# A change to a kernel

A Trainium2 kernel in raw Bass. Each change is traced through the code before it is run; then its result is given, and at the end why.

## The inputs

From the reference program:

~~~python
D_MODEL = 1024
BATCH = 1
SEQ = 512
DEPTH = 1
N_META = 16
BLOCK_Q = 128
A_HEADS = 8
A_HEAD_DIM = 64
A_WIDTH = A_HEADS * A_HEAD_DIM
IDX_HEADS = 8
IDX_DIM = 64
TOPK_MAX = 256
B_HEADS = 8
B_NOPE = 64
B_ROPE = 32
B_V = 64
B_WIDTH = B_HEADS * B_V
Q_LORA = 256
KV_LORA = 128
ROPE_THETA = 10000.0
REL_BUCKETS = 32
REL_MAX_DIST = 128
D_MIX = A_WIDTH + B_WIDTH
IN_SPLITS = (
    A_WIDTH,
    A_WIDTH,
    A_WIDTH,
    A_WIDTH,
    IDX_HEADS * IDX_DIM,
    IDX_DIM,
    IDX_HEADS,
    Q_LORA,
    KV_LORA,
    B_ROPE,
    B_WIDTH,
)
D_IN = sum(IN_SPLITS)
IN_OFFSETS = tuple(int(v) for v in np.cumsum(IN_SPLITS)[:-1])
ALPHA = (2.0 * DEPTH) ** 0.25
BETA = (8.0 * DEPTH) ** -0.25
LN_EPS = 1e-5
RMS_EPS = 1e-6
NEG = float(np.finfo(np.float32).min)
kernel_name = "hymba_dsa_mla_deepnorm"
_drawn_inputs = setup_inputs
def setup_inputs(seed: int = 0) -> dict:
    key = jax.random.key(seed)
    ks = jax.random.split(key, 16)
    f32 = jnp.float32
    nrm = lambda k, shape: jax.random.normal(k, shape, dtype=f32)
    return {
        "x": nrm(ks[0], (BATCH, SEQ, D_MODEL)),
        "meta_tokens": nrm(ks[1], (N_META, D_MODEL)),
        "ln_emb_g": 1.0 + 0.02 * nrm(ks[2], (D_MODEL,)),
        "ln_emb_b": 0.02 * nrm(ks[3], (D_MODEL,)),
        "w_in": nrm(ks[4], (DEPTH, D_MODEL, D_IN)) * D_MODEL ** -0.5,
        "w_uq": nrm(ks[5], (DEPTH, Q_LORA, B_HEADS * (B_NOPE + B_ROPE))) * Q_LORA ** -0.5,
        "q_norm_g": 1.0 + 0.02 * nrm(ks[6], (DEPTH, Q_LORA)),
        "w_ukv": nrm(ks[7], (DEPTH, KV_LORA, B_HEADS * (B_NOPE + B_V))) * KV_LORA ** -0.5,
        "kv_norm_g": 1.0 + 0.02 * nrm(ks[8], (DEPTH, KV_LORA)),
        "rel_bias": 0.2 * nrm(ks[9], (REL_BUCKETS, A_HEADS)),
        "w_out": nrm(ks[10], (DEPTH, D_MIX, D_MODEL)) * (D_MIX ** -0.5) * BETA,
        "ln_post_g": 1.0 + 0.02 * nrm(ks[11], (DEPTH, D_MODEL)),
        "ln_post_b": 0.02 * nrm(ks[12], (DEPTH, D_MODEL)),
    }
def setup_inputs(seed=0):
    import zlib
    import numpy as np
    out = dict(_drawn_inputs(seed))
    spreads = {}
    factors = {'ln_emb_g': 2.732,
     'ln_emb_b': 2.824,
     'q_norm_g': 8.0,
     'kv_norm_g': 8.0,
     'rel_bias': 8.0,
     'ln_post_g': 2.829,
     'ln_post_b': 2.887}
    for name, (base, spread) in spreads.items():
        noise = np.random.default_rng([zlib.crc32(name.encode()), seed]).standard_normal(out[name].shape)
        drawn = base * np.exp(spread * noise) if base else spread * noise
        out[name] = __import__('jax').numpy.asarray(drawn.astype(out[name].dtype))
    for name, factor in factors.items():
        out[name] = (out[name] * factor).astype(out[name].dtype)
    return out
~~~

## The kernel

This version passes the check below. Parts that the changes do not touch are left out, as marked.

~~~python
import math
from contextlib import ExitStack
import concourse.bass as bass
import concourse.mybir as mybir
import numpy as np
F32 = mybir.dt.float32
F32R = mybir.dt.float32r
BF16 = mybir.dt.bfloat16
ALU = mybir.AluOpType
ACT = mybir.ActivationFunctionType
AX_X = mybir.AxisListType.X
P = 128
D = 1024
DC = D // P
META = 16
NQ = 512
T = META + NQ
QT = NQ // P
TILES = [(4, META), (0, P), (1, P), (2, P), (3, P)]
HEADS = 8
HD = 64
PAIRS = HEADS // 2
ROPE = 32
QL = 256
KVL = 128
TOPK = 128
PICKED = TOPK - META
ROUNDS = PICKED // 8
SWAP = [*range(16, 32), *range(16)]
BUCKETS = 32
ALPHA = 2.0 ** 0.25
LN_EPS = 1e-5
RMS_EPS = 1e-6
SCALE_A = HD ** -0.5
SCALE_B = (HD + ROPE) ** -0.5
SCALE_W = HEADS ** -0.5
MASKED = float(2.0 ** 100)
FUTURE = -1e38
TAKEN = -3.4e38
QA, KA, VA, GA, QI, KI, WI, CQ, CKV, KPE, GB = 0, 512, 1024, 1536, 2048, 2560, 2624, 2632, 2888, 3016, 3048
CHUNKS = [(128 * j, min(128, T - 128 * j)) for j in range(5)]
KEYS = [r if j < QT else 2 * r for j, (t0, r) in enumerate(CHUNKS)]
NK = [META + 128 * (i + 1) for i in range(QT)]
POFF = [0, 144, 416, 816]
PW = 1344
SOFF = [800, 0, 1024, 272]
UNITS = [[3, 1, 0], [2]]
CO = [0, 512, 912, 1184, 1328]
IOFF = [896, 1024, 512, 0]
IW = 1280
VECW = 656
RING = 4
RAW = 3
BLOCKS = [("cq", 0), ("cq", 1), ("ckv", 0), ("kk", 0), ("qi", 0), ("qi", 1), ("gate", 0), ("gate", 1), ("qi", 2),
# ... lines 55 to 59 left out
EXTRA = [("out", 4), ("out", 5)]
NB = {b: n for n, b in enumerate(BLOCKS)}
UPQ = [(("uv", 0), 4), (("uqk", 2), 0), (("uqk", 2), 2), (("uqk", 2), 4)]
UPK = [(("uv", 0), 6), (("uv", 0), 7), (("uqk", 2), 6), (("uqk", 2), 7)]
SLOT, PREV = [], []
# ... lines 65 to 70 left out
    SLOT.append(_pos % RING)
    PREV.append(_owner.get(_pos % RING))
    _owner[_pos % RING] = len(SLOT) - 1
    _pos += 1
LOW_BY_DVE = [b in (("out", 0), ("out", 2), ("out", 4)) for b in BLOCKS]
FIRST_BLOCKS = 2
DIRECT = (0,)
HIGH_AT = [sum(2 if n in DIRECT else 1 for n in range(u + 1)) for u in range(DC)]
def last_reader(b):
    kind, n = BLOCKS[b]
    return {"ckv": ("ckv", 0, 1), "kk": ("kk", 0, 1),
            "uqpe": ("qpe", 1, 0), "uv": ("kn", 1, 1), "uqk": ("kn", 3, 1), "va": ("va", n // 2, 4),
            "ka": ("ka", n, 1), "out": ("out", n, 3)}.get(kind, (kind, n, 0))
def schedule():
    order, loaded = [], [0]
    def need(block, extra=0):
        while loaded[0] < len(BLOCKS) and (loaded[0] <= NB[block] or extra):
            prev = PREV[loaded[0]]
            if (prev is not None and ("J",) + last_reader(prev) not in order
                    or BLOCKS[loaded[0]] in EXTRA and ("S", 2 * HEADS - 1) not in order):
                assert loaded[0] > NB[block], (block, BLOCKS[prev])
                break
            extra -= loaded[0] > NB[block]
            order.append(("W", loaded[0]))
            loaded[0] += 1
    def job(kind, n=0, m=0, extra=1):
        block = {"cq": ("cq", 1), "ckv": ("ckv", 0), "kk": ("kk", 0), "qpe": ("uqpe", 0), "uv": ("uv", 0),
                 "qn": UPQ[n % PAIRS][0], "kn": UPK[n % PAIRS][0], "va": ("va", 2 * n + 1)}.get(kind, (kind, n))
        need(block)
        order.append(("J", kind, n, m))
        need(block, extra)
# ... lines 102 to 121 left out
    def pick(count):
        for _ in range(min(count, len(halves))):
            order.append(("TOPK", *halves.pop(0)))
# ... lines 125 to 218 left out
    for half in range(2):
# ... lines 220 to 236 left out
ORDER = schedule()
JOBS = [s[1:] for s in ORDER if s[0] == "J"]
NJ = {j: n for n, j in enumerate(JOBS)}
LAST_PIECES = [(0, 448), (448, 832), (832, D)]
TAIL = min(n for n, j in enumerate(JOBS) if j[0] == "out" and j[1] >= 4)
FRONT = range(NJ["uv", 0, 0], NJ["va", 0, 0] + 1)
def bank_of(j):
    if j in FRONT:
        n = (0, 2, 3, 1)[(j - FRONT[0]) % 4]
        return n if n >= 2 else (FRONT[0] + n) % 2
    if j >= TAIL:
        n = (j - TAIL) % 4
        return n if n >= 2 else (TAIL + n) % 2
    return j % 2
BANK = [bank_of(j) for j in range(len(JOBS))]
PRIOR = [max([i for i in range(j) if BANK[i] == BANK[j]], default=None) for j in range(len(JOBS))]
EMPTY = {"cq": (1, 0), "ckv": (1, 0), "kk": (4, 2), "qi": (1, 1), "gate": (1, 0), "qpe": (0, 2), "uv": (1, 0),
         "qn": (1, 1), "kn": (1, 1), "va": (1, 0), "qa": (2, 2), "ka": (4, 4), "out": (0, 1), "tq": (2, 0)}
BY_ACT, BY_DVE = [0], [0]
# ... lines 256 to 258 left out
BLOCK_OF = {"cq": lambda n, m: [("cq", 0), ("cq", 1)], "ckv": lambda n, m: [("ckv", 0)],
# ... lines 260 to 262 left out
MIXED = [s[1] for s in ORDER if s[0] == "MIX"]
LAST_JOB = [NJ[last_reader(_b)] for _b in range(len(BLOCKS))]
LAST_IN_JOB = max(n for n, j in enumerate(JOBS) if j[0] not in ("out", "tq"))
DROP_ROUNDS = (P - PICKED) // 8
TOPK_HALF = [lambda r: (3,), lambda r: (0, 1, 2) if r < DROP_ROUNDS else (1, 2)]
def topk_count(r, half):
    return 2 * sum(len(TOPK_HALF[half](n)) for n in range(r))
def build(nc, x, meta, ln_emb_g, ln_emb_b, rel_bias, ln_post_g, ln_post_b, weights, gains, onehot, cos_t,
          sin_t, out):
    vec_dram = nc.dram_tensor("bias_vector", (HEADS, VECW), F32, kind="Internal").ap()
    bias_dram = nc.dram_tensor("bias_by_distance", (HEADS, P, VECW), F32, kind="Internal").ap()
    ctx = ExitStack()
    with ctx:
        def sb(name, shape, dt=F32, into=None):
            return (into or ctx).enter_context(nc.sbuf_tensor(name, shape, dt))
        def sem(name):
            return ctx.enter_context(nc.semaphore(name))
        res = sb("res", [P, QT, D])
        hh = sb("hh", [P, DC, T], F32R)
        hl = sb("hl", [P, DC, T], F32R)
        raw = sb("raw", [P, RAW, DC, P])
        wh = sb("wh", [P, DC, RING * P], F32R)
# ... lines 285 to 305 left out
        mv = sb("mv", [P, 5, 2])
        rstd = sb("rstd", [P, 5])
# ... lines 308 to 313 left out
        gcol, bcol = gain[:, 0:DC], gain[:, DC:2 * DC]
# ... lines 315 to 334 left out
        bias = sb("bias", [P, 4, T], into=sparse)
# ... lines 336 to 352 left out
        ps_s = ctx.enter_context(nc.psum_tensor("ps_s", [P, 1536], F32))
        ps_t = ctx.enter_context(nc.psum_tensor("ps_t", [P, 1024], F32))
        ps_o = ctx.enter_context(nc.psum_tensor("ps_o", [P, 512], F32))
        ps_j = ctx.enter_context(nc.psum_tensor("ps_j", [P, 2, 512], F32))
        x_in = [sem(f"x_in{t}") for t in range(5)]
        par_in = sem("par_in")
# ... lines 359 to 361 left out
        raw_in = [sem(f"raw_in{s}") for s in range(RAW)]
# ... lines 363 to 368 left out
        made = sem("made")
        w_low = sem("w_low")
        w_low_dve = sem("w_low_dve")
        w_high = sem("w_high")
        w_high_dve = sem("w_high_dve")
        w_high_pool = sem("w_high_pool")
        xn_dve = sem("xn_dve")
        xn_act = sem("xn_act")
        first_in = [sem(f"first_in{b}") for b in range(FIRST_BLOCKS)]
        scaled = sem("scaled")
        res_done = sem("res_done")
        zeroed = sem("zeroed")
        stats = sem("stats")
        root = sem("root")
        xn_done = sem("xn_done")
        x_t = sem("x_t")
        h_aff = sem("h_aff")
        h_aff_act = sem("h_aff_act")
        h_high = sem("h_high")
# ... lines 388 to 392 left out
        meta_s = sem("meta_s")
# ... lines 394 to 437 left out
        def hbank(c):
            return (ps_s[:, 512:1024], ps_o[:, :], ps_t[:, 512:1024], ps_s[:, 1024:1536])[c % 4]
        def unit(u):
            i, a = u % 4, u // 4
            return (2 * i, 2 * i + 1), slice(META + 256 * a, META + 256 * a + 256)
        def ibank(h, u):
            w = (512, 512, 256)[u]
            if h % 2 == 0:
                return ps_s[:, 512 * u:512 * u + w]
            return ps_o[:, 0:w] if u == 2 else ps_t[:, 512 * u:512 * u + w]
        def job_bank(j):
            if BANK[j] >= 2:
                return ps_t[:, 512 * BANK[j] - 1024:512 * BANK[j] - 512]
            return ps_j[:, BANK[j], :]
        def vec_bank(n):
            return (ps_s[0:HEADS, 0:512], ps_t[0:HEADS, P:P + VECW - 512])[n]
        def mixed(low_, c):
            if c < 4:
                return (hl if low_ else hh)[:, c, 0:NQ]
            return (mbl if low_ else mbh)[:, c - 4, :]
        def cells(buf, b):
            kind = BLOCKS[b][0]
            rows = 4 if kind == "uqpe" else DC
            cols = {"kk": HD + ROPE + HEADS}.get(kind, P)
            return buf[:, 0:rows, 0:cols]
        def raw_of(b):
            return cells(raw[:, b % RAW, :, :], b)
        def ring_of(high, b):
            buf, slot = (wh if high else wl), SLOT[b]
            if slot >= RING:
                buf, slot = (wxh if high else wxl), slot - RING
            return cells(buf[:, :, slot * P:slot * P + P], b)
        def low_made(eng, b):
            eng.wait_ge(w_low, max(LOW_BY_DVE[:b + 1].count(False), FIRST_BLOCKS) + 4 - FIRST_BLOCKS)
            if any(LOW_BY_DVE[:b + 1]):
                eng.wait_ge(w_low_dve, LOW_BY_DVE[:b + 1].count(True))
        def slot_free(eng, b):
            if PREV[b] is not None:
                eng.wait_ge(job_mm, LAST_JOB[PREV[b]] + 1)
            if SLOT[b] >= RING:
                eng.wait_ge(s_min, 8 * HEADS)
        def high_made(eng, b):
            eng.wait_ge(w_high, b + 1 - FIRST_BLOCKS)
        def low_part(eng, b, done):
            high_made(eng, b)
            slot_free(eng, b)
            eng.tensor_tensor(ring_of(False, b), raw_of(b), ring_of(True, b).bitcast(F32),
                              ALU.subtract).then_inc(done, 1)
        def high_part(act, b):
            act.wait_ge(raw_in[b % RAW], 16 * (b // RAW + 1))
            slot_free(act, b)
            act.activation(ring_of(True, b), raw_of(b), ACT.Copy).then_inc(w_high, 1)
        def q_free(act, kind, n):
            if kind == "qi" and n >= 2:
                act.wait_ge(i_mm, 3 * (n - 1))
            if kind == "qa":
                act.wait_ge(i_mm, 3 * PAIRS)
                if n >= 2:
                    act.wait_ge(s_mm, 2 * (HEADS + 2 * n - 2))
        def k_free(act, n):
            if n:
                act.wait_ge(s_mm, 2 * (HEADS + 2 * n))
            else:
                act.wait_ge(s_mm, 2 * HEADS)
                act.wait_ge(job_mm, NJ["kn", PAIRS - 1, 1] + 1)
                act.wait_ge(rope_t, 2)
                act.wait_ge(low_dve, 3)
                act.wait_ge(kp, 5)
                act.wait_ge(qpe_in, 32 * PAIRS)
        block = ctx.enter_context(nc.Block())
        @block.sync
        def _(sp):
            sp.dma_start(x_meta, meta).then_inc(x_in[4], 16)
            def tile_in(t):
                sp.dma_start(res[:, t, :], x[0, t * P:(t + 1) * P, :]).then_inc(x_in[t], 16)
            tile_in(0)
            tile_in(1)
            sp.dma_start(gain[:, :], gains).then_inc(par_in, 16)
            sp.dma_start(rb[:, :], rel_bias).then_inc(par_in, 16)
            sp.dma_start(oh_sb, onehot).then_inc(oh_in, 16)
            tile_in(2)
            for half in range(2):
                c = slice(4 * half, 4 * half + 4)
                for b in range(FIRST_BLOCKS):
                    sp.dma_start(raw[:, b, c, :], weights[b, :, c, :]).then_inc(raw_in[b] if half else first_in[b], 16)
            tile_in(3)
            for b in range(FIRST_BLOCKS, len(BLOCKS)):
                if b >= RAW:
                    low_made(sp, b - RAW)
                sp.dma_start(raw_of(b), cells(weights[b], b)).then_inc(raw_in[b % RAW], 16)
                if b == 5:
                    sp.dma_start(cos_sb[:, :], cos_t).then_inc(tab_in, 16)
                    sp.dma_start(sin_sb[:, :], sin_t).then_inc(tab_in, 16)
                if b == 3:
                    sp.wait_ge(x_t, 1)
                    sp.dma_start(emb_g, ln_emb_g.partition_broadcast(P)).then_inc(emb_in, 16)
                    sp.dma_start(emb_b, ln_emb_b.partition_broadcast(P)).then_inc(emb_in, 16)
# ... lines 535 to 537 left out
            for t in range(QT - 1):
                sp.wait_ge(y_pool, t + 1)
                sp.dma_start(out[0, t * P:(t + 1) * P, :], res[:, t, :]).then_inc(y_out, 16)
            for n in (0, 2):
                a, b = LAST_PIECES[n]
                sp.wait_ge(y_done, n + 1)
                sp.dma_start(out[0, NQ - P:NQ, a:b], res[:, QT - 1, a:b]).then_inc(y_out, 16)
            sp.wait_ge(y_out, 16 * (QT + 2))
        @block.gpsimd
        def _(pool):
# ... lines 548 to 560 left out
            pool.affine_select(out=ci[:, NQ - P:NQ], in_=ci[:, NQ - P:NQ], compare_op=ALU.is_ge, fill=FUTURE,
                               base=0, pattern=[[-1, P]], channel_multiplier=1).then_inc(made, 1)
            for i in range(QT):
                last = mask[:, POFF[i] + NK[i] - 144:POFF[i] + NK[i]]
                pool.affine_select(out=last, in_=last, compare_op=ALU.is_ge, fill=MASKED, base=META,
                                   pattern=[[-1, 144]], channel_multiplier=1).then_inc(made, 1)
            def first_high(n):
                pool.wait_ge(raw_in[0] if n else first_in[0], 16)
                c = slice(4 * n, 4 * n + 4)
                pool.tensor_copy(wh[:, c, 0:P], raw[:, 0, c, :]).then_inc(w_high_pool, 1)
            first_high(0)
            first_high(1)
            for n in range(4):
                c = slice(2 * n, 2 * n + 2)
                pool.wait_ge(w_high_pool, n // 2 + 1)
                pool.wait_ge(w_high_dve, n // 2 + 1)
                pool.tensor_tensor(wl[:, c, 0:2 * P].rearrange("p c (b n) -> p b c n", b=2), raw[:, 0:2, c, :],
                                   wh[:, c, 0:2 * P].rearrange("p c (b n) -> p b c n", b=2).bitcast(F32),
                                   ALU.subtract).then_inc(w_low, 1)
            for stage, *arg in ORDER:
                if stage == "W":
                    if arg[0] > 1 and not LOW_BY_DVE[arg[0]]:
                        low_part(pool, arg[0], w_low)
                elif stage == "RES":
                    t = arg[0] // 2
                    pool.wait_ge(emb_in, 32)
                    pool.wait_ge(x_t, DC + 1)
                    if arg[0] % 2 == 0:
                        pool.tensor_tensor(res[:, t, :], res[:, t, :], emb_g, ALU.mult).then_inc(res_done, 1)
                    else:
                        pool.wait_ge(res_done, 2 * t + 1)
                        pool.tensor_tensor(res[:, t, :], res[:, t, :], emb_b, ALU.add).then_inc(res_done, 1)
                elif stage == "KPE":
                    k0, k1 = k_b[HD:HD + ROPE, 0, :], k_b[HD:HD + ROPE, 1, :]
# ... lines 595 to 597 left out
                    pool.wait_ge(tab_in, 32)
                    pool.tensor_tensor(k1, k1, cos_sb[HD:HD + ROPE, :], ALU.mult).then_inc(kp, 1)
                    pool.tensor_tensor(k0, k0, sin_sb[HD:HD + ROPE, :], ALU.mult).then_inc(kp, 1)
                    pool.wait_ge(kp, 3)
                    pool.tensor_tensor(k0, k0, k1, ALU.add).then_inc(kp, 1)
                    pool.wait_ge(kp, 4)
                    pool.tensor_copy(k1, k0).then_inc(kp, 1)
# ... lines 605 to 637 left out
                elif stage == "LNC" and arg[0] == QT - 2:
# ... lines 639 to 641 left out
                    pool.wait_ge(xn_done, t + 1)
                    pool.tensor_tensor(y, y, post_b, ALU.add).then_inc(y_pool, 1)
                elif stage == "LNC" and arg[0] < QT - 1:
                    t = arg[0]
                    y = res[:, t, :]
                    pool.wait_ge(post_in, 32)
                    pool.wait_ge(xn_done, t + 1)
                    pool.tensor_tensor(y, y, post_g, ALU.mult).then_inc(ln_pool, 1)
                    pool.wait_ge(ln_pool, t + 1)
                    pool.tensor_tensor(y, y, post_b, ALU.add).then_inc(y_pool, 1)
        @block.scalar
        def _(act):
            def spread_bias(h):
                src = bass.AP(bias_dram.tensor, h * P * VECW, [[VECW - 1, P], [1, T]])
                if h >= 4:
                    act.wait_ge(folded, QT * (h - 3))
                act.dma_start(bias[:, h % 4, :], src).then_inc(bias_in[h], 16)
            def deviation(n):
                t, r = TILES[n]
                act.wait_ge(stats, n + 1)
                act.activation(rstd[0:r, t:t + 1], mv[0:r, t, 1:2], ACT.Sqrt, bias=eps_ln[0:r, 0:1]).then_inc(root, 1)
            def normal(n, need):
                t, r = TILES[n]
                src = x_meta if t == 4 else res[:, t, :]
                act.wait_ge(shift, need)
                act.activation(src, src, ACT.Identity, bias=nmr[0:r, t:t + 1],
                               scale=rstd[0:r, t:t + 1]).then_inc(xn_act, 1)
            def high(u):
                chunks, s = unit(u)
                act.wait_ge(x_t, u + 2)
                for n, c in enumerate(chunks):
                    half = hbank(u)[:, 256 * n:256 * n + 256]
                    if u in DIRECT:
                        act.activation(hh[:, c, s], half, ACT.Identity, bias=bcol[:, c:c + 1],
                                       scale=gcol[:, c:c + 1]).then_inc(h_high, 1)
                    else:
                        act.activation(half, half, ACT.Identity, bias=bcol[:, c:c + 1],
                                       scale=gcol[:, c:c + 1]).then_inc(h_aff_act, 1)
                if u not in DIRECT:
                    act.wait_ge(h_aff_act, 2 * sum(n not in DIRECT for n in range(u + 1)))
                    act.activation(hh[:, chunks[0]:chunks[1] + 1, s], hbank(u).rearrange("p (c n) -> p c n", c=2),
                                   ACT.Copy).then_inc(h_high, 1)
            deviation(0)
            normal(0, 2)
            deviation(1)
            normal(1, 4)
            deviation(2)
            act.wait_ge(par_in, 32)
            high(0)
            deviation(3)
            high(1)
            high(2)
            deviation(4)
            high(3)
            high(4)
            high_part(act, 2)
            high(5)
            high(6)
            high(7)
            for stage, *arg in ORDER:
                if stage == "W":
                    if arg[0] >= 3:
                        high_part(act, arg[0])
                elif stage == "J":
                    kind, n, m = arg
# ... lines 707 to 710 left out
                    if kind == "cq":
                        act.activation(cq_t[:, n, :], bank, ACT.Copy).then_inc(job_act, 1)
                        act.wait_ge(job_act, BY_ACT[j + 1])
                        act.activation(cqh[:, n, :], cq_t[:, n, :], ACT.Square).then_inc(sq_high, 1)
                    elif kind == "ckv":
                        s = slice(264 * m, 264 * m + 264)
                        act.activation(ckv_t[:, s], bank[:, 0:264], ACT.Copy).then_inc(job_act, 1)
                        act.wait_ge(job_act, BY_ACT[j + 1])
                        act.activation(ckh[:, s], ckv_t[:, s], ACT.Square).then_inc(sq_high, 1)
                    elif kind == "kk":
                        for v in range(2):
                            act.activation(ki[HD * v:HD * v + HD, 0, 264 * m:264 * m + 264], bank[0:HD, 0:264],
                                           ACT.Copy).then_inc(job_act, 1)
                        act.activation(k_b[HD:HD + ROPE, 1, 264 * m:264 * m + 264], bank[HD:HD + ROPE, 0:264],
                                       ACT.Copy).then_inc(job_act, 1)
                        a, b = (META, 0) if m == 0 else (0, 264 - META)
                        act.activation(wit[:, b:b + 264 - a], bank[HD + ROPE:HD + ROPE + HEADS, a:264],
                                       ACT.Copy).then_inc(job_act, 1)
                    elif kind == "qi":
                        q_free(act, kind, n)
# ... lines 731 to 763 left out
                    elif kind == "tq":
                        k = n % 2
                        act.activation(pt[:, k, CO[2] + META:CO[2] + META + 256], bank[:, 0:256],
                                       ACT.Copy).then_inc(job_act, 1)
                        act.activation(pt[:, k, CO[3] + META:CO[3] + META + P], bank[:, 256:384],
                                       ACT.Copy).then_inc(job_act, 1)
                    elif kind == "ka":
                        k_free(act, n)
                        for e in range(2):
                            for v in range(2):
                                act.activation(ks[HD * v:HD * v + HD, e, v, 264 * m:264 * m + 264],
                                               bank[HD * e:HD * e + HD, 0:264], ACT.Copy).then_inc(job_act, 1)
                elif stage == "QPE":
                    n = arg[0]
# ... lines 778 to 789 left out
                    act.wait_ge(kp, 5)
                    act.wait_ge(qpe_in, 32 * PAIRS)
                    for h in range(3):
                        spread_bias(h)
                elif stage == "VEC":
                    act.wait_ge(vec_mm, 2)
                    for n in range(2):
                        w = (512, VECW - 512)[n]
                        act.activation(vec_sb[:, 512 * n:512 * n + w], vec_bank(n), ACT.Copy, scale=-1.0).then_inc(vec_cp, 1)
                    act.wait_ge(vec_cp, 2)
                    act.dma_start(vec_dram, vec_sb).then_inc(vec_out, 16)
                elif stage == "SS" and arg[0] == 0:
                    act.wait_ge(ss_mm, 1)
                    act.activation(rq, ps_s[:, 0:NQ], ACT.Sqrt, bias=eps_rms[:, 0:1], scale=1.0 / QL).then_inc(root, 1)
                elif stage == "SS":
                    act.wait_ge(ss_mm, 2)
                    for m in range(2):
                        act.activation(rkv[:, 264 * m:264 * m + 264], ps_s[:, 512 + 512 * m:776 + 512 * m], ACT.Sqrt,
                                       bias=eps_rms[:, 0:1], scale=1.0 / KVL).then_inc(root, 1)
                elif stage == "CAST" and arg[0] == 0:
                    for c in range(2):
                        act.wait_ge(normed, c + 1)
                        act.activation(cqh[:, c, :], cq_t[:, c, :], ACT.Copy).then_inc(low_act, 1)
                elif stage == "CAST":
                    act.wait_ge(normed, 3)
                    act.activation(ckh[:, :], ckv_t, ACT.Copy).then_inc(low_act, 1)
                elif stage == "WI":
                    act.wait_ge(wi_mm, 1)
                    act.activation(wi[:, :, :], ps_o[:, 0:QT * HEADS].rearrange("p (t h) -> p t h", t=QT),
                                   ACT.Copy, scale=SCALE_W).then_inc(wi_cp, 1)
                elif stage == "I":
                    h = arg[0]
# ... lines 822 to 854 left out
                elif stage == "LNB":
# ... lines 856 to 862 left out
                    if t == QT - 2:
                        act.wait_ge(centred, 2)
                        act.wait_ge(shift, 7 + 2 * t + 1)
                        y = res[:, t, :]
                        act.activation(y, y, ACT.Identity, scale=rstd[:, t:t + 1]).then_inc(xn_done, 1)
                    elif t < QT - 2:
                        act.wait_ge(shift, 7 + 2 * t + 2)
                        y = res[:, t, :]
                        act.activation(y, y, ACT.Identity, bias=nmr[:, t:t + 1], scale=rstd[:, t:t + 1]).then_inc(xn_done, 1)
        @block.vector
        def _(dve):
            dve.memset(eps_ln[:, :], LN_EPS).then_inc(eps, 1)
            dve.memset(eps_rms[:, :], RMS_EPS).then_inc(eps, 1)
            dve.wait_ge(eps, 2)
            def stat(n, half):
                t, r = TILES[n]
                src = x_meta if t == 4 else res[:, t, :]
                if half == 0:
                    dve.wait_ge(x_in[t], 16)
                dve.bn_stats(st[0:r, t, half, :], src[0:r, 512 * half:512 * half + 512]).then_inc(bn_s, 1)
                if half == 1:
                    dve.wait_ge(bn_s, 2 * n + 2)
                    dve.bn_aggr(mv[0:r, t, :], st[0:r, t, :, :].rearrange("p a b -> p (a b)")).then_inc(stats, 1)
            def inverse(n, done):
                t, r = TILES[n]
                dve.wait_ge(root, n + 1)
                dve.reciprocal(rstd[0:r, t:t + 1], rstd[0:r, t:t + 1]).then_inc(shift, 1)
                dve.wait_ge(shift, done)
                if n < 2:
                    dve.scalar_tensor_tensor(out=nmr[0:r, t:t + 1], in0=mv[0:r, t, 0:1], scalar=-1.0,
                                             in1=rstd[0:r, t:t + 1], op0=ALU.mult, op1=ALU.mult).then_inc(shift, 1)
                else:
                    dve.tensor_scalar(res[:, t, :], res[:, t, :], mv[:, t, 0:1], rstd[:, t:t + 1], ALU.subtract,
                                      ALU.mult).then_inc(xn_dve, 1)
            def first_high(n):
                dve.wait_ge(raw_in[1] if n else first_in[1], 16)
                c = slice(4 * n, 4 * n + 4)
                dve.tensor_copy(wh[:, c, P:2 * P], raw[:, 1, c, :]).then_inc(w_high_dve, 1)
            def low(u):
                chunks, s = unit(u)
                dve.wait_ge(h_high, HIGH_AT[u])
                if u in DIRECT:
                    for n, c in enumerate(chunks):
                        half = hbank(u)[:, 256 * n:256 * n + 256]
                        dve.tensor_scalar(half, half, gcol[:, c:c + 1], bcol[:, c:c + 1], ALU.mult,
                                          ALU.add).then_inc(h_aff, 1)
                    dve.wait_ge(h_aff, 2 * sum(n in DIRECT for n in range(u + 1)))
                c = slice(chunks[0], chunks[1] + 1)
                dve.tensor_tensor(hl[:, c, s], hbank(u).rearrange("p (c n) -> p c n", c=2), hh[:, c, s].bitcast(F32),
                                  ALU.subtract).then_inc(h_low, 1)
            stat(0, 0)
            stat(0, 1)
            stat(1, 0)
            inverse(0, 1)
            stat(1, 1)
            stat(2, 0)
            inverse(1, 3)
            stat(2, 1)
            stat(3, 0)
            inverse(2, 5)
            first_high(0)
            stat(3, 1)
            first_high(1)
            dve.wait_ge(par_in, 32)
            low(0)
            stat(4, 0)
            stat(4, 1)
            inverse(3, 6)
            low(1)
            inverse(4, 7)
            low(2)
            low(3)
            mt = iw[:, 1024:1024 + P].rearrange("p (c n) -> p c n", c=DC)
            pm = ps_t[:, 0:P].rearrange("p (c n) -> p c n", c=DC)
            dve.wait_ge(x_t, 1)
            dve.tensor_tensor(mt, pm, gcol[:, :].unsqueeze(2).broadcast_to((P, DC, META)), ALU.mult).then_inc(meta_s, 1)
            dve.wait_ge(meta_s, 1)
            dve.tensor_tensor(mt, mt, bcol[:, :].unsqueeze(2).broadcast_to((P, DC, META)), ALU.add).then_inc(meta_s, 1)
            dve.wait_ge(meta_s, 2)
            dve.tensor_copy(hh[:, :, 0:META], mt).then_inc(meta_s, 1)
            dve.wait_ge(meta_s, 3)
            dve.tensor_tensor(hl[:, :, 0:META], mt, hh[:, :, 0:META].bitcast(F32), ALU.subtract).then_inc(meta_s, 1)
            for u in range(4, DC):
                low(u)
            for buf, x, count in ((hh, 0, h_high), (hl, META, h_low)):
                dve.wait_ge(count, HIGH_AT[-1] if x == 0 else DC)
                dve.tensor_copy(ht[:, :, x:x + META], buf[:, :, T - META:T]).then_inc(tails, 1)
            for stage, *arg in ORDER:
                if stage == "W":
                    if LOW_BY_DVE[arg[0]]:
                        low_part(dve, arg[0], w_low_dve)
                elif stage == "J":
# ... lines 955 to 959 left out
                    if kind == "cq":
                        dve.wait_ge(job_act, BY_ACT[j + 1])
                        dve.tensor_tensor(cq_sq[:, n, :], cq_t[:, n, :], cq_t[:, n, :], ALU.mult).then_inc(squared, 1)
                        dve.wait_ge(squared, 2 * n + 1)
                        dve.wait_ge(sq_high, n + 1)
                        dve.tensor_tensor(cql[:, n, :], cq_sq[:, n, :], cqh[:, n, :].bitcast(F32),
                                          ALU.subtract).then_inc(squared, 1)
                    elif kind == "ckv":
                        s = slice(264 * m, 264 * m + 264)
                        dve.wait_ge(job_act, BY_ACT[j + 1])
                        dve.tensor_tensor(ckv_sq[:, s], ckv_t[:, s], ckv_t[:, s], ALU.mult).then_inc(squared, 1)
                        dve.wait_ge(squared, 4 + 2 * m + 1)
                        dve.wait_ge(sq_high, 2 + m + 1)
                        dve.tensor_tensor(ckl[:, s], ckv_sq[:, s], ckh[:, s].bitcast(F32),
                                          ALU.subtract).then_inc(squared, 1)
                    elif kind == "kk":
                        dve.wait_ge(job_act, BY_ACT[j] + 2)
# ... lines 977 to 1190 left out
                elif stage == "LNB":
# ... lines 1192 to 1206 left out
                    for a, b in LAST_PIECES:
                        y = res[:, t, a:b]
                        dve.scalar_tensor_tensor(out=y, in0=y, scalar=rstd[:, t:t + 1], in1=post_b[:, a:b],
                                                 op0=ALU.mult, op1=ALU.add).then_inc(y_done, 1)
        @block.tensor
        def _(pe):
            def busy(count):
                for _ in range(count):
                    pe.transpose(ps_j[:, 1, 0:P], ident[:, :], ident[:, :])
# ... lines 1216 to 1218 left out
            for c in range(DC):
                last = pe.transpose(ps_t[:, c * META:(c + 1) * META], x_meta[:, c * P:(c + 1) * P],
                                    ident[0:META, 0:META])
            last.then_inc(x_t, 1)
            pe.wait_ge(oh_in, 16)
            pe.wait_ge(par_in, 32)
            for n, (a, b) in enumerate([(0, 512), (512, VECW)]):
                pe.matmul(vec_bank(n), rb[:, :], oh_sb[:, a:b], start=True, stop=True).then_inc(vec_mm, 1)
            def spread(u):
                chunks, s = unit(u)
                if u >= 4:
                    pe.wait_ge(h_low, u - 3)
                for n, c in enumerate(chunks):
                    for k in range(2):
                        a = 256 * n + P * k
                        last = pe.transpose(hbank(u)[:, a:a + P], res[:, 2 * (u // 4) + k, c * P:(c + 1) * P], ident[:, :])
                last.then_inc(x_t, 1)
            def high(u):
                chunks, s = unit(u)
                a = 256 * (u // 4)
                pe.wait_ge(w_high_pool, u % 4 // 2 + 1)
                pe.wait_ge(w_high_dve, u % 4 // 2 + 1)
                for n, c in enumerate(chunks):
                    pe.wait_ge(h_high, HIGH_AT[u] - int(u in DIRECT and n == 0))
                    for k in range(2):
                        pe.matmul(ps_j[:, k, a:a + 256], wh[:, c, k * P:k * P + P], hh[:, c, s], start=c == 0, stop=False,
                                  skip_group_check=True)
                pe.wait_ge(w_low, u % 4 + 1)
                for c in chunks:
                    for k in range(2):
                        pe.matmul(ps_j[:, k, a:a + 256], wl[:, c, k * P:k * P + P], hh[:, c, s], start=False, stop=False,
                                  skip_group_check=True)
            def low(u):
                chunks, s = unit(u)
                a = 256 * (u // 4)
                pe.wait_ge(h_low, u + 1)
                for k in range(2):
                    for c in chunks:
                        last = pe.matmul(ps_j[:, k, a:a + 256], wh[:, c, k * P:k * P + P], hl[:, c, s], start=False,
                                         stop=c == DC - 1, skip_group_check=True)
                    if u == DC - 1:
                        last.then_inc(job_mm, 1)
            pe.wait_ge(xn_act, 2)
            pe.wait_ge(xn_dve, 1)
            spread(0)
            spread(1)
            spread(2)
            spread(3)
            high(0)
            high(1)
            low(0)
            high(2)
            low(1)
            high(3)
            pe.wait_ge(xn_dve, 3)
            spread(4)
            low(2)
            low(3)
            spread(5)
            high(4)
            spread(6)
            high(5)
            low(4)
            spread(7)
            high(6)
            low(5)
            high(7)
            low(6)
            low(7)
            pe.wait_ge(meta_s, 4)
            def passes(dst, weights, states, rows, flip=False, ready=None, part=(True, True)):
                (wa, wb), (ha, hb) = weights, states
                n, count = 0, 3 * len(rows)
                for r in rows:
                    if ready:
                        ready(r)
                    for w, h in ((wa, ha), (wa, hb), (wb, ha)):
                        a, b = (h(r), w(r)) if flip else (w(r), h(r))
                        last = pe.matmul(dst, a, b, start=n == 0 and part[0], stop=n == count - 1 and part[1])
                        n += 1
                return last
            def both(high, low_, f):
                return (lambda r: f(high, r)), (lambda r: f(low_, r))
            def output_part(n, m, start, end):
                high, low_, s = wh, wl, SLOT[NB["out", n]] * P
                if s >= RING * P:
                    high, low_, s = wxh, wxl, s - RING * P
                base = 4 if n < 4 else 0
                def ready(i):
                    pe.wait_ge(mix_h, MIXED.index(base + i) + 1)
                    pe.wait_ge(mix_l, MIXED.index(base + i) + 1 + int(base == 0 and i >= 2))
                dst = job_bank(NJ["out", n, m])[:, 0:256].rearrange("p (a n) -> p a n", a=2)
                return passes(dst, both(high, low_, lambda x, i: x[:, 2 * i:2 * i + 2, s:s + P]),
                              both(False, True, lambda x, i: mixed(x, base + i)[:, m * P:m * P + P]), range(start, end),
                              flip=True, ready=ready if n in (0, 4, 5) and m == 0 else None, part=(start == 0, end == 4))
            def bank_free(j):
                if PRIOR[j] is None and BANK[j] >= 2:
                    pe.wait_ge(i_add, 4 * HEADS)
                elif BANK[j] >= 2 and j >= TAIL > PRIOR[j]:
                    pe.wait_ge(t_act, 2 * HEADS)
                    pe.wait_ge(t_dve, 2 * HEADS)
                elif PRIOR[j] is not None:
                    pe.wait_ge(job_act, BY_ACT[PRIOR[j] + 1])
                    if BY_DVE[PRIOR[j] + 1]:
                        pe.wait_ge(job_dve, BY_DVE[PRIOR[j] + 1])
# ... lines 1324 to 1551 left out
def tables():
    half = BUCKETS // 2
    k = np.arange(VECW)
    dist = np.maximum(np.where(k <= T, NK[-1] - P - k, NK[-1] - P + VECW - k), 0)
    far = half + (np.log(np.maximum(dist, 1).astype(np.float32) / np.float32(half))
                  / np.float32(math.log(128 / half)) * np.float32(BUCKETS - half)).astype(np.int32)
    bucket = np.where(dist < half, dist, np.minimum(far, BUCKETS - 1))
    onehot = (np.arange(BUCKETS)[:, None] == bucket[None, :]).astype(np.float32)
    freq = np.float32(10000.0) ** (-np.arange(0, ROPE, 2, dtype=np.float32) / np.float32(ROPE))
    ang = np.arange(T, dtype=np.float32)[None, :] * freq.astype(np.float32)[:, None]
    cos, sin = np.cos(ang), np.sin(ang)
    return onehot, np.tile(np.concatenate([cos, cos]), (4, 1)), np.tile(np.concatenate([-sin, sin]), (4, 1))
NAMES = ["x", "meta_tokens", "ln_emb_g", "ln_emb_b", "rel_bias", "ln_post_g", "ln_post_b"]
def kernel(**inputs):
# ... lines 1566 to 1575 left out
    args = [nc.dram_tensor(n, a.shape, mybir.dt.from_np(a.dtype), kind="ExternalInput").ap()
            for n, a in arrays.items()]
    out = nc.dram_tensor("out", (1, NQ, D), F32, kind="ExternalOutput").ap()
# ... lines 1579 to 1582 left out
~~~

## The check

Each version is built for the chip and then run in the instruction-level simulator with its race detector on. The run must end, and the outputs must be finite and agree with the reference within bounds. A version can fail by a data race, a semaphore race, a deadlock, NaN or inf, wrong values, a read of memory that it has not written, or a refusal by the build. The simulator fills memory that was never written with NaN and refuses most reads of bytes that still belong to an earlier tile.

## Change 1, to the kernel above

~~~diff
--- before.py
+++ after.py
@@ -74,8 +74,8 @@
     _pos += 1
 LOW_BY_DVE = [b in (("out", 0), ("out", 2), ("out", 4)) for b in BLOCKS]
 FIRST_BLOCKS = 2
-DIRECT = (0,)
-HIGH_AT = [sum(2 if n in DIRECT else 1 for n in range(u + 1)) for u in range(DC)]
+SHARED = (0, 4, 5, 6, 7)
+GAINS = [sum(1 if n in SHARED else 2 for n in range(u + 1)) for u in range(DC)]
 def last_reader(b):
     kind, n = BLOCKS[b]
     return {"ckv": ("ckv", 0, 1), "kk": ("kk", 0, 1),
@@ -372,6 +372,7 @@
         w_high = sem("w_high")
         w_high_dve = sem("w_high_dve")
         w_high_pool = sem("w_high_pool")
+        w_first_act = sem("w_first_act")
         xn_dve = sem("xn_dve")
         xn_act = sem("xn_act")
         first_in = [sem(f"first_in{b}") for b in range(FIRST_BLOCKS)]
@@ -477,7 +478,10 @@
             if SLOT[b] >= RING:
                 eng.wait_ge(s_min, 8 * HEADS)
         def high_made(eng, b):
-            eng.wait_ge(w_high, b + 1 - FIRST_BLOCKS)
+            if b == FIRST_BLOCKS:
+                eng.wait_ge(w_high_pool, 3)
+            else:
+                eng.wait_ge(w_high, b - FIRST_BLOCKS)
         def low_part(eng, b, done):
             high_made(eng, b)
             slot_free(eng, b)
@@ -520,7 +524,8 @@
                 c = slice(4 * half, 4 * half + 4)
                 for b in range(FIRST_BLOCKS):
                     sp.dma_start(raw[:, b, c, :], weights[b, :, c, :]).then_inc(raw_in[b] if half else first_in[b], 16)
-            tile_in(3)
+                if half == 0:
+                    tile_in(3)
             for b in range(FIRST_BLOCKS, len(BLOCKS)):
                 if b >= RAW:
                     low_made(sp, b - RAW)
@@ -564,19 +569,23 @@
                 last = mask[:, POFF[i] + NK[i] - 144:POFF[i] + NK[i]]
                 pool.affine_select(out=last, in_=last, compare_op=ALU.is_ge, fill=MASKED, base=META,
                                    pattern=[[-1, 144]], channel_multiplier=1).then_inc(made, 1)
-            def first_high(n):
-                pool.wait_ge(raw_in[0] if n else first_in[0], 16)
-                c = slice(4 * n, 4 * n + 4)
-                pool.tensor_copy(wh[:, c, 0:P], raw[:, 0, c, :]).then_inc(w_high_pool, 1)
-            first_high(0)
-            first_high(1)
-            for n in range(4):
+            def first_low(n):
                 c = slice(2 * n, 2 * n + 2)
-                pool.wait_ge(w_high_pool, n // 2 + 1)
-                pool.wait_ge(w_high_dve, n // 2 + 1)
                 pool.tensor_tensor(wl[:, c, 0:2 * P].rearrange("p c (b n) -> p b c n", b=2), raw[:, 0:2, c, :],
                                    wh[:, c, 0:2 * P].rearrange("p c (b n) -> p b c n", b=2).bitcast(F32),
                                    ALU.subtract).then_inc(w_low, 1)
+            pool.wait_ge(w_first_act, 1)
+            pool.wait_ge(w_high_dve, 1)
+            first_low(0)
+            first_low(1)
+            for b in range(FIRST_BLOCKS):
+                pool.wait_ge(raw_in[b], 16)
+                pool.tensor_copy(wh[:, 4:8, b * P:b * P + P], raw[:, b, 4:8, :]).then_inc(w_high_pool, 1)
+            pool.wait_ge(w_high_pool, 2)
+            first_low(2)
+            first_low(3)
+            pool.wait_ge(raw_in[2], 16)
+            pool.tensor_copy(ring_of(True, 2), raw_of(2)).then_inc(w_high_pool, 1)
             for stage, *arg in ORDER:
                 if stage == "W":
                     if arg[0] > 1 and not LOW_BY_DVE[arg[0]]:
@@ -666,38 +675,40 @@
                 act.wait_ge(shift, need)
                 act.activation(src, src, ACT.Identity, bias=nmr[0:r, t:t + 1],
                                scale=rstd[0:r, t:t + 1]).then_inc(xn_act, 1)
+            def gains_of(u):
+                act.wait_ge(x_t, u + 2)
+                for n, c in enumerate(unit(u)[0][0:1 if u in SHARED else 2]):
+                    half = hbank(u)[:, 256 * n:256 * n + 256]
+                    act.activation(half, half, ACT.Identity, bias=bcol[:, c:c + 1],
+                                   scale=gcol[:, c:c + 1]).then_inc(h_aff_act, 1)
             def high(u):
                 chunks, s = unit(u)
-                act.wait_ge(x_t, u + 2)
-                for n, c in enumerate(chunks):
-                    half = hbank(u)[:, 256 * n:256 * n + 256]
-                    if u in DIRECT:
-                        act.activation(hh[:, c, s], half, ACT.Identity, bias=bcol[:, c:c + 1],
-                                       scale=gcol[:, c:c + 1]).then_inc(h_high, 1)
-                    else:
-                        act.activation(half, half, ACT.Identity, bias=bcol[:, c:c + 1],
-                                       scale=gcol[:, c:c + 1]).then_inc(h_aff_act, 1)
-                if u not in DIRECT:
-                    act.wait_ge(h_aff_act, 2 * sum(n not in DIRECT for n in range(u + 1)))
-                    act.activation(hh[:, chunks[0]:chunks[1] + 1, s], hbank(u).rearrange("p (c n) -> p c n", c=2),
-                                   ACT.Copy).then_inc(h_high, 1)
+                act.wait_ge(h_aff_act, GAINS[u])
+                if u in SHARED:
+                    act.wait_ge(h_aff, SHARED.index(u) + 1)
+                act.activation(hh[:, chunks[0]:chunks[1] + 1, s], hbank(u).rearrange("p (c n) -> p c n", c=2),
+                               ACT.Copy).then_inc(h_high, 1)
             deviation(0)
             normal(0, 2)
             deviation(1)
             normal(1, 4)
             deviation(2)
+            act.wait_ge(first_in[0], 16)
+            act.activation(wh[:, 0:4, 0:P], raw[:, 0, 0:4, :], ACT.Copy).then_inc(w_first_act, 1)
             act.wait_ge(par_in, 32)
+            gains_of(0)
             high(0)
+            gains_of(1)
             deviation(3)
             high(1)
+            gains_of(2)
+            deviation(4)
             high(2)
-            deviation(4)
+            gains_of(3)
             high(3)
-            high(4)
-            high_part(act, 2)
-            high(5)
-            high(6)
-            high(7)
+            for u in range(4, DC):
+                gains_of(u)
+                high(u)
             for stage, *arg in ORDER:
                 if stage == "W":
                     if arg[0] >= 3:
@@ -892,21 +903,17 @@
                     dve.scalar_tensor_tensor(out=nmr[0:r, t:t + 1], in0=mv[0:r, t, 0:1], scalar=-1.0,
                                              in1=rstd[0:r, t:t + 1], op0=ALU.mult, op1=ALU.mult).then_inc(shift, 1)
                 else:
-                    dve.tensor_scalar(res[:, t, :], res[:, t, :], mv[:, t, 0:1], rstd[:, t:t + 1], ALU.subtract,
-                                      ALU.mult).then_inc(xn_dve, 1)
-            def first_high(n):
-                dve.wait_ge(raw_in[1] if n else first_in[1], 16)
-                c = slice(4 * n, 4 * n + 4)
-                dve.tensor_copy(wh[:, c, P:2 * P], raw[:, 1, c, :]).then_inc(w_high_dve, 1)
+                    for x in (0, 512):
+                        part = res[:, t, x:x + 512]
+                        dve.tensor_scalar(part, part, mv[:, t, 0:1], rstd[:, t:t + 1], ALU.subtract,
+                                          ALU.mult).then_inc(xn_dve, 1)
+            def share(u):
+                dve.wait_ge(x_t, u + 2)
+                c, half = unit(u)[0][1], hbank(u)[:, 256:512]
+                dve.tensor_scalar(half, half, gcol[:, c:c + 1], bcol[:, c:c + 1], ALU.mult, ALU.add).then_inc(h_aff, 1)
             def low(u):
                 chunks, s = unit(u)
-                dve.wait_ge(h_high, HIGH_AT[u])
-                if u in DIRECT:
-                    for n, c in enumerate(chunks):
-                        half = hbank(u)[:, 256 * n:256 * n + 256]
-                        dve.tensor_scalar(half, half, gcol[:, c:c + 1], bcol[:, c:c + 1], ALU.mult,
-                                          ALU.add).then_inc(h_aff, 1)
-                    dve.wait_ge(h_aff, 2 * sum(n in DIRECT for n in range(u + 1)))
+                dve.wait_ge(h_high, u + 1)
                 c = slice(chunks[0], chunks[1] + 1)
                 dve.tensor_tensor(hl[:, c, s], hbank(u).rearrange("p (c n) -> p c n", c=2), hh[:, c, s].bitcast(F32),
                                   ALU.subtract).then_inc(h_low, 1)
@@ -920,10 +927,11 @@
             stat(2, 1)
             stat(3, 0)
             inverse(2, 5)
-            first_high(0)
+            dve.wait_ge(first_in[1], 16)
+            dve.tensor_copy(wh[:, 0:4, P:2 * P], raw[:, 1, 0:4, :]).then_inc(w_high_dve, 1)
+            dve.wait_ge(par_in, 32)
+            share(0)
             stat(3, 1)
-            first_high(1)
-            dve.wait_ge(par_in, 32)
             low(0)
             stat(4, 0)
             stat(4, 1)
@@ -931,7 +939,15 @@
             low(1)
             inverse(4, 7)
             low(2)
+            share(4)
             low(3)
+            share(5)
+            low(4)
+            share(6)
+            low(5)
+            share(7)
+            low(6)
+            low(7)
             mt = iw[:, 1024:1024 + P].rearrange("p (c n) -> p c n", c=DC)
             pm = ps_t[:, 0:P].rearrange("p (c n) -> p c n", c=DC)
             dve.wait_ge(x_t, 1)
@@ -942,10 +958,8 @@
             dve.tensor_copy(hh[:, :, 0:META], mt).then_inc(meta_s, 1)
             dve.wait_ge(meta_s, 3)
             dve.tensor_tensor(hl[:, :, 0:META], mt, hh[:, :, 0:META].bitcast(F32), ALU.subtract).then_inc(meta_s, 1)
-            for u in range(4, DC):
-                low(u)
             for buf, x, count in ((hh, 0, h_high), (hl, META, h_low)):
-                dve.wait_ge(count, HIGH_AT[-1] if x == 0 else DC)
+                dve.wait_ge(count, DC)
                 dve.tensor_copy(ht[:, :, x:x + META], buf[:, :, T - META:T]).then_inc(tails, 1)
             for stage, *arg in ORDER:
                 if stage == "W":
@@ -1236,10 +1250,13 @@
             def high(u):
                 chunks, s = unit(u)
                 a = 256 * (u // 4)
-                pe.wait_ge(w_high_pool, u % 4 // 2 + 1)
-                pe.wait_ge(w_high_dve, u % 4 // 2 + 1)
-                for n, c in enumerate(chunks):
-                    pe.wait_ge(h_high, HIGH_AT[u] - int(u in DIRECT and n == 0))
+                if u % 4 < 2:
+                    pe.wait_ge(w_first_act, 1)
+                    pe.wait_ge(w_high_dve, 1)
+                else:
+                    pe.wait_ge(w_high_pool, 2)
+                pe.wait_ge(h_high, u + 1)
+                for c in chunks:
                     for k in range(2):
                         pe.matmul(ps_j[:, k, a:a + 256], wh[:, c, k * P:k * P + P], hh[:, c, s], start=c == 0, stop=False,
                                   skip_group_check=True)
@@ -1262,28 +1279,29 @@
             pe.wait_ge(xn_dve, 1)
             spread(0)
             spread(1)
+            pe.wait_ge(xn_dve, 2)
             spread(2)
             spread(3)
             high(0)
+            low(0)
             high(1)
-            low(0)
             high(2)
             low(1)
+            pe.wait_ge(xn_dve, 6)
+            spread(4)
             high(3)
-            pe.wait_ge(xn_dve, 3)
-            spread(4)
             low(2)
+            spread(5)
             low(3)
-            spread(5)
+            spread(6)
             high(4)
-            spread(6)
+            spread(7)
+            low(4)
             high(5)
-            low(4)
-            spread(7)
+            low(5)
             high(6)
-            low(5)
+            low(6)
             high(7)
-            low(6)
             low(7)
             pe.wait_ge(meta_s, 4)
             def passes(dst, weights, states, rows, flip=False, ready=None, part=(True, True)):
~~~

### Trace

1. Hunks in order.
- `DIRECT`/`HIGH_AT` become `SHARED = (0, 4, 5, 6, 7)` and `GAINS`.
- New semaphore `w_first_act`.
- `high_made`: block 2 waits on `w_high_pool`, later blocks on `w_high` with a count one lower.
- Sync: `tile_in(3)` goes between the two weight halves.
- Pool: `first_low`, copies of `wh[:, 4:8]`, and block 2's high part.
- Scalar: `gains_of`, `high`, a copy of `wh[:, 0:4, 0:P]`, new order; `high_part(act, 2)` removed.
- Vector: `inverse` in two halves (`xn_dve` twice), `share(u)` on `hbank(u)[:, 256:512]`, `low` simplified, the meta block moved behind `low(7)`, tail wait `DC`.
- Tensor: waits in `high`, one `xn_dve` wait added and one changed to 6, reordered calls.

2. Counts. `GAINS` = 1, 3, 5, 7, 8, 9, 10, 11. Scalar increments `h_aff_act` once for units 0, 4 to 7 and twice for 1 to 3, which matches. `SHARED.index(u) + 1` = 1, 2, 3, 4, 5 for units 0, 4, 5, 6, 7, and vector runs share(0), share(4) through share(7) in that order. `h_high` rises once per unit, so `u + 1` and the tail's 8 are right. Unprinted users of `h_high`, if any, cannot be checked.

3. Are the split normalisations awaited correctly? `inverse(2, 5)` gives `xn_dve` 1 for columns 0:512 of tile 1 and 2 for 512:1024. spread(0) and spread(1) read chunks 0 to 3, columns below 512, after 1; spread(2) and spread(3) read chunks 4 to 7 after 2. Tile 2 gives 3 and 4, tile 3 gives 5 and 6, and spread(4) waits for 6. Each half reads only itself, `mv` and `rstd`. This closes.

4. First weights. Scalar writes `wh[:, 0:4, 0:P]` after `first_in[0]`; vector writes `wh[:, 0:4, P:2 * P]` after `first_in[1]`. Pool waits for both and makes `wl` chunks 0 to 3. It then writes `wh[:, 4:8]` of both blocks after `raw_in[b]`, and `pool.wait_ge(w_high_pool, 2)` covers the cross-core ordering the Trainium skill asks for on Pool. Tensor's `high` waits `w_first_act` and `w_high_dve` for chunks 0 to 3, and `w_high_pool` 2 for chunks 4 to 7. `w_low >= u % 4 + 1` matches `first_low(n)` covering chunks 2n and 2n+1.

5. Does raw slot reuse still hold? Block 3 overwrites `raw[:, 0]` after `low_made(0)`: `w_low >= 4`, which follows `first_low(3)` and so every copy. Block 4 also needs 4. Block 5 overwrites slot 2 after `max(3, 2) + 2 = 5`, which is `low_part(pool, 2)`; that waits `w_high_pool >= 3`, the copy into `ring_of(True, 2)`. Block 3's high part makes `w_high` 1, and `b - FIRST_BLOCKS` is 1. `raw_in[2]` is read at 16 before block 5 can add to it. Closed, apart from unprinted direct waits on `w_high`.

6. Deadlock walk. Tensor issues spread(0) to spread(3); `x_t` reaches 5. Unit 0: scalar's gains, vector's share, `high(0)`, stat(3, 1), low(0). Scalar's deviation(3) needs `stats` 4, which vector gives before low(0). Scalar's deviation(4) needs 5, given after low(0). Vector's inverse(3, 6) and inverse(4, 7) then supply `xn_dve` 6. spread(4) sets `x_t` 6 and frees share(4); low(3) on vector follows. spread(5) needs `h_low` 2, tensor low(3) needs 4, spread(6) needs 3. share(6) needs `x_t` 8, available before `high(4)`. share(7) needs 9 from spread(7), which follows `high(4)`; that needs `h_high` 5, independent of share(7). Units 5 to 7 drain in turn. No cycle.

7. Accumulation. `start=c == 0` in `high(4)` clears the bits of the whole bank in `ps_j`, including columns 0:256. The new order is high(0), low(0), high(1), high(2), low(1), high(3), low(2), low(3), and only then `high(4)`. The first group is complete. Its stop is in low(3); the second group's is in low(7). `job_mm` comes after both halves. Closed.

8. Meta block. `pm` in `ps_t[:, 0:P]` is now read after low(7). Tensor waits `meta_s` 4 before its later passes. Bank 2 jobs wait for `i_add`, so the bytes survive until then in the printed uses. `VEC` on scalar reads `vec_bank(1)` in the same bank; whether that may now coincide with the read of `pm` depends on left-out order lines. Open, and read against read.

9. Does anything order the two engines inside a shared unit? For u = 0, `hbank(0)` is `ps_s[:, 512:1024]`, exactly one 2 KiB bank, on 128 partitions. Scalar: `act.wait_ge(x_t, u + 2)`, then an activation in place on columns 0:256. Vector: `dve.wait_ge(x_t, u + 2)`, then `tensor_scalar(half, half, ...)` in place on `hbank(u)[:, 256:512]`. Both wait for the same `x_t` 2. Scalar waits for `h_aff` only in `high(u)`, after its own write was issued; vector waits for `h_high` only in `low` and, at the tail, after all of them. Nothing puts either write before the other.

10. The bytes are disjoint, so at byte level there is no overlap. The PSUM page of the Trainium skill states the hazard per bank and 32-partition quadrant: scalar and vector accesses there at once collide even at disjoint columns, and colliding writes are mostly dropped. All four quadrants are shared here. Both engines normally reach unit 0's wait before spread(0) ends, so overlap is likely. Units 4 to 7 repeat it on `ps_s`, `ps_o`, `ps_t` and `ps_s`; there vector may be delayed by low(2) or low(3), but no wait separates the pair.

11. Did the earlier form have this? The removed `low(0)` waited `HIGH_AT[0]` = 2, both scalar reads, before writing even the first half. The other units left both gains on scalar, and vector read only after `h_high`. So the removed code ordered these two engines' accesses to the bank in every unit, and the new `share` breaks exactly that. After the collision point, the semaphores are sound: scalar's copy waits `h_aff` and `h_aff_act`, and vector's low waits `h_high`.

12. Legality: vector `tensor_scalar` has one PSUM input, SBUF pointer scalars of one dtype and a 4-byte output; scalar and pool copies of weights stay in SBUF. All legal.

13. Weighing: counts, slot reuse, accumulation and progress all hold. One fault remains: unordered scalar and vector accesses with writes in one PSUM bank, met first at unit 0. The forecast is a bank conflict. The doubt is whether the detector treats disjoint columns of one bank as a conflict; if it does not, the printed lines give no other failure.

Verdict before the run: it fails with a data race (chance of passing: 45 in 100).

### Result

The version failed with a data race.

~~~text
PsumBankConflict: PSUM bank conflict (core 0): Activation READ(ps_s) and the earlier DVE WRITE(ps_s) both use PSUM bank 1, partitions 0-31, and nothing orders them: the earlier instruction is DVE instruction #21 and engine Activation is only synchronized with DVE instructions through #18.
Prior Instruction I-1372 : DVE TensorScalarPtr wait:S[x_t]>=2 out=[dt.float32@ps_s_set+768:[[1536, 128], [1, 256]]] in=[dt.float32@ps_s_set+768:[[1536, 128], [1, 256]], dt.float32@gain_set+1:[[19, 128], [1, 1]], dt.float32@gain_set+9:[[19, 128], [1, 1]]] op0=AluOpType.mult reverse0=False op1=AluOpType.add reverse1=False apply_transpose=False is_tensor_scalar_addr=False is_scalar_tensor_tensor=False is_tensor_tensor_scan=False negate_second_output=False  update:S[h_aff]++1
Current Instruction I-608 : ACT Activation wait:S[x_t]>=2 out=[dt.float32@ps_s_set+512:[[1536, 128], [1, 256]]] in=[dt.float32@ps_s_set+512:[[1536, 128], [1, 256]], dt.float32@gain_set+8:[[19, 128], [1, 1]], dt.float32@gain_set:[[19, 128], [1, 1]], 0] func=ActivationFunctionType.Identity  update:S[h_aff_act]++1
~~~

## Trying a fix

Steps 9 and 10 found it: DVE #21 is `share(0)` at ps_s+768, Activation its gain at +512; Activation is synchronized only through #18. `share` must wait for the unit's scalar gain. Step 8's unordered reads of the `pm` bank get a `meta_s` wait in `VEC`.

~~~diff
--- before.py
+++ after.py
@@ -804,4 +804,5 @@
                         spread_bias(h)
                 elif stage == "VEC":
+                    act.wait_ge(meta_s, 1)
                     act.wait_ge(vec_mm, 2)
                     for n in range(2):
@@ -909,5 +910,5 @@
                                           ALU.mult).then_inc(xn_dve, 1)
             def share(u):
-                dve.wait_ge(x_t, u + 2)
+                dve.wait_ge(h_aff_act, GAINS[u])
                 c, half = unit(u)[0][1], hbank(u)[:, 256:512]
                 dve.tensor_scalar(half, half, gcol[:, c:c + 1], bcol[:, c:c + 1], ALU.mult, ALU.add).then_inc(h_aff, 1)
~~~

`GAINS[u]` counts every scalar gain through unit u, and those gains follow `x_t`, so each shared bank passes from tensor to scalar to vector and back to scalar through `h_aff`. No gain waits for its own share, and `meta_s` 1 needs nothing after scalar's `high(7)`, so no cycle arises. The remaining risk is a second fault in the moved meta block or a left-out wait on `w_high`. A pass is likely. Chance of passing: 82 in 100.

The patched version passed the check.

The run confirms the wait on `h_aff_act` in `share`; the patched version was not run on a chip. It cures the fault and keeps the shared units, giving up the overlap of a unit's two gains. "Step 8's unordered reads" guesses at left-out order lines: the printed lines only leave them open. No run had the `share` wait without the `VEC` wait, so the `VEC` wait is not proven needed.

## Why change 1 failed

The deciding rule is in the message and on the PSUM page of the Trainium skill: accesses of two engines to one bank and quadrant must be ordered, whatever the columns. Before the change, vector's wait for scalar's `h_high` gave that order. By the page a chip is at risk too: if the two accesses overlap in time it raises `PSUM_COLLISION`, and colliding writes are mostly dropped. The change itself was not run on a chip.

The trace in hindsight. The forecast was right, and by the real cause. Steps 9 and 10 decided it, and step 11 correctly named what ordered the engines before. The counts in steps 2, 3, 5 and 6 recount correctly.

Step 13 is right that counts, slot reuse, accumulation and progress hold in the printed lines, but its "One fault remains" claims too much, since step 8 had left a second bank pair open: scalar `VEC` reading `vec_bank(1)` against vector's read of `pm`, both in the first bank of `ps_t`. Two reads collide too, by the same page. No printed wait of the failing version orders them, though left-out order lines might; the patched version adds `act.wait_ge(meta_s, 1)`. The first result settles step 13's doubt about disjoint columns. Step 4's wait holds, but no cross-core case arises there: the Pool copies into `wh` and `first_low` cover the same 128 partitions, so each Q7 core reads what it wrote itself.

To carry over. When a change splits PSUM work between two of the tensor, scalar and vector engines, map each part to its 2 KiB bank and its 32-partition quadrants. Where the parts share a bank and a quadrant, look for waits that order the two accesses, even if their columns are disjoint or both only read. When a block that accesses PSUM is moved, recheck which waits still order the other engines' accesses to the same bank and quadrants.
